# A change to a kernel

A Trainium2 kernel in Tile. Each change is traced through the code before it is run; then its result is given, and at the end why.

## The inputs

From the reference program:

~~~python
D_MODEL = 1024
BATCH = 1
SEQ = 512
DEPTH = 2
CHUNK = 64
Q_BLOCK = 128
N_MIXERS = 2
ATTN_HEADS = 8
ATTN_HEAD_DIM = 64
ATTN_WIDTH = ATTN_HEADS * 2 * ATTN_HEAD_DIM
ROPE_DIM = ATTN_HEAD_DIM // 4
ROPE_THETA = 500000.0
CONV_WIDTH = 3
CONV_CH = D_MODEL
D_FF = -(-8 * D_MODEL // (3 * 256)) * 256
ALPHA = (2 * DEPTH) ** 0.25
BETA = (8 * DEPTH) ** -0.25
N_ATTN_LAYERS = (DEPTH + 1) // 2
N_CONV_LAYERS = DEPTH // 2
LN_EPS = 1e-5
NEG_INF = -1e30
DEPTH_2 = 1
N_HEADS_ATTN = 8
N_KV_HEADS = 2
HEAD_DIM_ATTN = 64
ATTN_GROUP = N_HEADS_ATTN // N_KV_HEADS
WINDOW = 128
ATTN_BLOCK = WINDOW
N_REL_BUCKETS = 32
REL_MAX_DISTANCE = 128
N_HEADS_MLSTM = 4
HEAD_DIM_MLSTM = 128
MLSTM_CHUNK = 64
CONV_WIDTH_2 = 5
ATTN_Q_W = N_HEADS_ATTN * HEAD_DIM_ATTN
ATTN_KV_W = N_KV_HEADS * HEAD_DIM_ATTN
MLSTM_W = N_HEADS_MLSTM * HEAD_DIM_MLSTM
MLSTM_GATE_W = 2 * 2 * N_HEADS_MLSTM
MERGE_W = 2 * D_MODEL
D_IN_PROJ = sum(IN_SPLITS)
N_GROUPS = 4
EXPERTS_PER_GROUP = 8
TOP_K_EXPERT = 2
def setup_inputs(seed=0):
    out = dict(first_inputs(seed))
    for name, value in second_inputs(seed + 1).items():
        if name != "x":
            out[name + "_2"] = value
    return out
def setup_inputs(seed=0):
    import zlib
    import numpy as np
    out = dict(_drawn_inputs(seed))
    spreads = {}
    factors = {'attn_lambda_q2': 5.712,
     'attn_subln_g': 2.909,
     'norm1_g_2': 3.376,
     'attn_q_gain_2': 6.664,
     'attn_k_gain_2': 7.375,
     'attn_sink_2': 8.0,
     'mlstm_conv_b_2': 18.733,
     'mlstm_out_gain_2': 4.933,
     'merge_b_2': 7.072,
     'norm2_g_2': 2.704,
     'b_router_group_2': 3.343,
     'b_router_expert_2': 3.149}
    for name, (base, spread) in spreads.items():
        noise = np.random.default_rng([zlib.crc32(name.encode()), seed]).standard_normal(out[name].shape)
        drawn = base * np.exp(spread * noise) if base else spread * noise
        out[name] = __import__('jax').numpy.asarray(drawn.astype(out[name].dtype))
    for name, factor in factors.items():
        out[name] = (out[name] * factor).astype(out[name].dtype)
    return out
~~~

## The kernel

This version passes the check below. Parts that the changes do not touch are left out, as marked.

~~~python
import math
from contextlib import ExitStack
from itertools import chain, islice
import concourse.bass as bass
import concourse.tile as tile
from concourse import mybir
from concourse._compat import with_exitstack
F32 = mybir.dt.float32
F32R = mybir.dt.float32r
BF16 = mybir.dt.bfloat16
I32 = mybir.dt.int32
U32 = mybir.dt.uint32
# ... lines 13 to 18 left out
P = 128
T = 512
NT = T // P
D = 1024
KD = D // P
# ... lines 24 to 33 left out
def blocks_kernel(ctx: ExitStack, tc: tile.TileContext, a, out):
# ... lines 35 to 41 left out
    psum = ctx.enter_context(tc.tile_pool(name="psum", bufs=4, space=PSUM))
# ... lines 43 to 45 left out
    ring = dense.enter_context(tc.tile_pool(name="ring", bufs=2))
    def pbank(tag, name="pb"):
        return psum.tile([P, T], F32, tag=tag, name=name)
    def split(hi, lo, src):
        act.activation(hi, src, AF.Copy)
        dve.tensor_tensor(out=lo, in0=src, in1=hi.bitcast(F32), op=ALU.subtract)
    class Weights:
        def __init__(self):
            self.plan, self.raw, self.parts, self.n = [], {}, {}, 0
        def add(self, src, kt, cols, gain=None):
            self.plan.append((src, kt, cols, gain))
        def load(self, i):
            if i < len(self.plan) and i not in self.raw:
                src, kt, cols, gain = self.plan[i]
                raw = ring.tile([P, kt, cols], F32, tag="raw", name="raw")
                if callable(src):
                    src(raw)
                else:
                    for k0, k1 in ((0, kt // 2), (kt // 2, kt)) if i == 0 else ((0, kt),):
                        nc.sync.dma_start(raw[:, k0:k1], src[k0 * P:k1 * P].rearrange("(k p) c -> p k c", p=P))
                if gain is not None:
                    nc.gpsimd.tensor_tensor(out=raw, in0=raw, in1=gain().unsqueeze(2).to_broadcast([P, kt, cols]),
                                            op=ALU.mult)
                self.raw[i] = raw
        def prepare(self, i):
            if i < len(self.plan) and i not in self.parts:
                self.load(i)
# ... lines 73 to 76 left out
                for k0, k1 in ((0, hk), (hk, kt))[:kt]:
                    split(hi[:, k0:k1], lo[:, k0:k1], self.raw[i][:, k0:k1])
                self.parts[i] = (hi, lo)
        def get(self):
            i = self.n
            self.n += 1
            self.prepare(i)
            self.load(i + 1)
            self.prepare(i + 1)
            self.load(i + 2)
            return self.parts.pop(i)
    W = Weights()
    def weave(*streams):
        live = [[0, n, g] for g, n in streams]
        while live:
            e = min(live, key=lambda e: e[0] / e[1])
            e[0] += 1
            if next(e[2], live) is live:
                live.remove(e)
    def run(gen):
        for _ in gen:
            pass
    def mm3(ps, ah, al, bh, bl, start, stop):
        pe.matmul(ps, al, bh, start=start, stop=False)
        pe.matmul(ps, ah, bl, start=False, stop=False)
        pe.matmul(ps, ah, bh, start=False, stop=stop)
# ... lines 103 to 129 left out
    def to_T_half(xt, src, t, g):
        ps = psum.tile([P, 4, P], F32, tag="m", name="tp")
        for j in range(4):
            pe.transpose(ps[:, j, :], src[:, j * P:(j + 1) * P], ident)
        split(xt[0][:, 4 * g:4 * g + 4, t * P:(t + 1) * P],
              xt[1][:, 4 * g:4 * g + 4, t * P:(t + 1) * P], ps)
    def to_T(xt, src, t):
        for g in range(2):
            to_T_half(xt, src[:, g * 512:(g + 1) * 512], t, g)
    VEC = {}
    vecs = const.tile([P, P], F32, tag="vecs", name="vecs")
    def load_vectors(pool):
# ... lines 142 to 154 left out
        act.activation(vecs, vps, AF.Copy)
# ... lines 156 to 160 left out
    def make_bias(pool):
# ... lines 162 to 166 left out
        ps = pbank("m", "bps")
        pe.matmul(ps[0:8], tab, oh, start=True, stop=True)
        sb = pool.tile([8, T], F32, tag="pr1", name="sb")
        act.activation(sb, ps[0:8], AF.Copy)
        nc.gpsimd.dma_start(bias_dram, sb)
    class Norm:
        def __init__(self, g, b):
            self.g = lnp.tile([P, D], F32, tag="g", name="g")
            self.b = lnp.tile([P, D], F32, tag="b", name="b")
            nc.gpsimd.dma_start(self.g, bcast_rows(g, D))
            nc.gpsimd.dma_start(self.b, bcast_rows(b, D))
            self.sums = small.tile([P, NT, 2], F32, tag="lns", name="lns", bufs=2)
        def residual(self, t, half, ps):
            sl = X[:, t, half * 512:(half + 1) * 512]
            dve.scalar_tensor_tensor(out=sl, in0=sl, scalar=ALPHA, in1=ps, op0=ALU.mult, op1=ALU.add,
                                     accum_out=self.sums[:, t, half:half + 1])
            self.scr = ps
        def tile(self, t):
            x, s = X[:, t, :], self.sums[:, t]
            nm = small.tile([P, 2], F32, tag="lnm", name="lnm")
            for i, c in enumerate((HALF_MEAN, 1.0)):
                dve.tensor_scalar(out=nm[:, i:i + 1], in0=s[:, 0:1], scalar1=s[:, 1:2], scalar2=-c / D,
                                  op0=ALU.add, op1=ALU.mult)
            ss = small.tile([P, 2], F32, tag="nss", name="nss")
            for hh in range(2):
                act.activation(self.scr, x[:, hh * 512:(hh + 1) * 512], AF.Square, scale=HALF_MEAN,
                               bias=nm[:, 0:1], accum_out=ss[:, hh:hh + 1])
            dve.scalar_tensor_tensor(out=x, in0=x, scalar=nm[:, 1:2], in1=self.g, op0=ALU.add, op1=ALU.mult)
            rs = rms_scale(ss, LN_EPS)
            dve.scalar_tensor_tensor(out=x, in0=x, scalar=rs, in1=self.b, op0=ALU.mult, op1=ALU.add)
    HALF_MEAN = (0.5 / D) ** 0.5
    def rms_half(t, hh, ss, scr):
        act.activation(scr, X[:, t, hh * 512:(hh + 1) * 512], AF.Square, scale=HALF_MEAN,
                       accum_out=ss[:, hh:hh + 1])
    def rms_scale(ss, eps):
        h = small.tile([P, 1], F32, tag="ns1", name="ns1")
        dve.tensor_scalar(out=h, in0=ss[:, 0:1], scalar1=ss[:, 1:2], scalar2=0.5 * eps,
                          op0=ALU.add, op1=ALU.add)
        rs = small.tile([P, 1], F32, tag="nrs", name="nrs")
        newton(rs, h, 1)
        return rs
    def out_parts(nk):
        parts = [(k, min(4, nk - k)) for k in range(0, nk, 4)]
        return parts, (parts if len(parts) == 2 else [parts[-1]] + parts[:-1])
    def plan_out(w, nk, first=None):
        for half, pp in enumerate(out_parts(nk)):
            for k0, kt in (first if half == 0 and first else pp):
                W.add(w[k0 * P:(k0 + kt) * P, half * 512:(half + 1) * 512], kt, 512)
    def out_half0(kh, kl, nk, fin, first=None):
        banks = [None] * NT
        seen = 0
        for k0, kt in first or out_parts(nk)[0]:
            wh, wl = W.get()
            for t in range(NT):
                if banks[t] is None:
                    banks[t] = pbank("g", "po")
                for k in range(kt):
                    mm3(banks[t], kh[:, k0 + k, t * P:(t + 1) * P], kl[:, k0 + k, t * P:(t + 1) * P],
                        wh[:, k, :], wl[:, k, :], seen + k == 0, seen + k == nk - 1)
                if seen + kt == nk:
                    fin(t, 0, banks[t])
                yield
            seen += kt
    def out_half1(kh, kl, nk, fin, done):
        pp = out_parts(nk)[1]
        banks = [None] * NT
        seen = 0
        for k0, kt in pp[:-2]:
            wh, wl = W.get()
            for t in range(NT):
                if banks[t] is None:
                    banks[t] = pbank("g", "po")
                for k in range(kt):
                    mm3(banks[t], kh[:, k0 + k, t * P:(t + 1) * P], kl[:, k0 + k, t * P:(t + 1) * P],
                        wh[:, k, :], wl[:, k, :], seen + k == 0, False)
                yield
            seen += kt
        ws = [(k0, kt) + W.get() for k0, kt in pp[-2:]]
        for t in range(NT):
            if banks[t] is None:
                banks[t] = pbank("g", "po")
            s = seen
            for k0, kt, wh, wl in ws:
                for k in range(kt):
                    mm3(banks[t], kh[:, k0 + k, t * P:(t + 1) * P], kl[:, k0 + k, t * P:(t + 1) * P],
                        wh[:, k, :], wl[:, k, :], s == 0, s == nk - 1)
                    s += 1
# ... lines 254 to 259 stand in the diff
            for evac, (wh, wl) in zip(evacs, ws):
                ps = psum.tile([P, 256], F32, tag="g", name="pq")
                for k in range(KD):
                    mm3(ps, xt[0][:, k, t * P:(t + 1) * P], xt[1][:, k, t * P:(t + 1) * P],
                        wh[:, k, :], wl[:, k, :], k == 0, k == KD - 1)
                evac(t, ps)
                yield
# ... lines 267 to 284 stand in the diff
        load_xt(t)
    with tc.tile_pool(name="att", bufs=2, side="right", reuse_waits="tile") as ap_, \
            tc.tile_pool(name="att1", bufs=1, side="right", reuse_waits="tile") as a1:
        V = a1.tile([P, NT, D], F32, tag="V", name="V")
        oT = (a1.tile([P, KD, T], F32R, tag="oh", name="oh"), a1.tile([P, KD, T], F32R, tag="ol", name="ol"))
        plan_out(a["attn_w_o"][0], KD, WO_FIRST)
        def rotary(x):
            v = x.rearrange("p t (c e) -> p t c e", e=64)
            x1, x2 = v[:, :, :, 0:8], v[:, :, :, 8:16]
            cc = rope[:, 0].unsqueeze(2).to_broadcast([P, NT, 4, 8])
            ss = rope[:, 1].unsqueeze(2).to_broadcast([P, NT, 4, 8])
            tmp = ap_.tile([P, 4, NT * 4, 8], F32, tag="pr1", name="rt")
            tmp = [tmp[:, i].rearrange("p (t c) e -> p t c e", c=4) for i in range(4)]
            for o, i0, i1 in ((0, x1, cc), (1, x2, ss), (2, x2, cc), (3, x1, ss)):
                dve.tensor_tensor(out=tmp[o], in0=i0, in1=i1, op=ALU.mult)
# ... lines 300 to 313 stand in the diff
                pe.transpose(ps[:, t * P:(t + 1) * P], qk[n, h // 2][:, t, h % 2 * P:(h % 2 + 1) * P], ident)
            return ps
        def head_start(h):
            kT = ap_.tile([P, 2, T], F32R, tag="kT", name="kT")
            qT = ap_.tile([P, 2, 2, T], F32R, tag="qT", name="qT")
            up, down = slice(0, 64), slice(64, P)
            ps = head_turned("k", h)
            for c, rows in enumerate((up, down)):
                split(kT[up, c], kT[down, c], ps[rows])
            ps = head_turned("q", h)
            for c, rows in enumerate((up, down)):
                split(qT[up, c, 0], qT[down, c, 0], ps[rows])
                split(qT[down, c, 1], qT[up, c, 1], ps[rows])
            return dict(kT=kT, qT=qT, o=ap_.tile([P, NT, P], F32, tag="o", name="o"),
                        ss=ap_.tile([P, NT], F32, tag="ss", name="ss"))
        def head_scores(u):
            t, qT, kT = u["t"], u["qT"], u["kT"]
            nk = (t + 1) * P
            mx = small.tile([P, 2], F32, tag="mx", name="mx")
            sm = small.tile([P, 2], F32, tag="sm", name="sm")
            S = []
            for c in range(2):
                s = pbank("m", "sc")
                for i in (1, 0):
                    pe.matmul(s[:, :nk], qT[:, c, i, t * P:(t + 1) * P], kT[:, c, :nk], start=i == 1, stop=i == 0)
                dve.memset(s[0:64, nk - 64:nk], NEG)
                dve.reduce_max(out=mx[:, c:c + 1], in_=s[:, :nk], axis=AX.X)
                S.append(s)
            dve.tensor_scalar(out=mx, in0=mx, scalar1=-0.125, scalar2=None, op0=ALU.mult)
            pr = [ap_.tile([P, T], F32, tag=f"pr{c}", name="pr") for c in range(2)]
            for c in range(2):
                act.activation(pr[c][:, :nk], S[c][:, :nk], AF.Exp, bias=mx[:, c:c + 1], scale=0.125,
                               accum_out=sm[:, c:c + 1])
            rc = small.tile([P, 2], F32, tag="rc", name="rc")
            dve.reciprocal(rc, sm)
            cf = small.tile([P, 1], F32, tag="cf", name="cf")
            dve.scalar_tensor_tensor(out=cf, in0=sm[:, 0:1], scalar=nlam, in1=rc[:, 1:2],
                                     op0=ALU.mult, op1=ALU.mult)
            dve.scalar_tensor_tensor(out=pr[0][:, :nk], in0=pr[1][:, :nk], scalar=cf,
                                     in1=pr[0][:, :nk], op0=ALU.mult, op1=ALU.add)
            u["pr"], u["rc"] = pr[0], rc
        def head_turn(u):
            pr, t = u["pr"], u["t"]
            nk = (t + 1) * P
            pt = pbank("m", "pta")
            for b in range(t + 1):
                pe.transpose(pt[:, b * P:(b + 1) * P], pr[:, b * P:(b + 1) * P], ident)
            u["aT"] = ap_.tile([P, T], F32, tag="aT", name="aT", bufs=1)
            act.activation(u["aT"][:, :nk], pt[:, :nk], AF.Copy)
        def head_values(u):
            h, t, rc, o, ss, aT = (u[n] for n in ("h", "t", "rc", "o", "ss", "aT"))
            po = pbank("m", "pov")
            for b in range(t + 1):
                pe.matmul(po[:, :P], aT[:, b * P:(b + 1) * P], V[:, b, h * P:(h + 1) * P],
                          start=b == 0, stop=b == t)
            act.activation(o[:, t, :], po[:, :P], AF.Copy, scale=rc[:, 0:1])
            act.activation(po[:, P:2 * P], po[:, :P], AF.Square, scale=rc[:, 0:1], accum_out=ss[:, t:t + 1])
        def head_norm(u, t0, t1):
            o, ss = u["o"], u["ss"]
            rs = small.tile([P, NT], F32, tag="rs4", name="rs4")
            rsqrt(rs[:, t0:t1], ss[:, t0:t1], t1 - t0, LN_EPS, 1.0 / P)
            for t in range(t0, t1):
                dve.tensor_scalar(out=o[:, t, :], in0=o[:, t, :], scalar1=rs[:, t:t + 1], scalar2=None,
                                  op0=ALU.mult)
        def head_out(u, t0, t1):
            h, o, sl = u["h"], u["o"], slice(t0 * P, t1 * P)
            pt = pbank("m", "pto")
            for t in range(t0, t1):
                pe.transpose(pt[:, t * P:(t + 1) * P], o[:, t, :], ident)
            act.activation(oT[0][:, h, sl], pt[:, sl], AF.Copy, scale=gsub)
            dve.scalar_tensor_tensor(out=oT[1][:, h, sl], in0=pt[:, sl], scalar=gsub,
                                     in1=oT[0][:, h, sl].bitcast(F32), op0=ALU.mult, op1=ALU.subtract)
        def attend():
            units = [dict(h=h, t=t) for h in range(8) for t in range(NT)]
            n = len(units)
            heads = {0: head_start(0)}
            ends = {i: (0, NT) for i in range(NT - 1, n - 1, NT)} | {n - 2: (0, NT - 1), n - 1: (NT - 1, NT)}
            for i in range(n + 2):
                if i < n:
                    u = units[i]
                    h = u["h"]
                    u.update(heads[h])
                    head_scores(u)
                    if u["t"] == 2 and h + 1 < 8:
                        heads[h + 1] = head_start(h + 1)
                    yield
                if i > 1:
                    head_values(units[i - 2])
                    if i - 2 in ends:
                        head_norm(units[i - 2], *ends[i - 2])
                    yield
                if 0 < i <= n:
                    head_turn(units[i - 1])
                    yield
                if i - 3 in ends:
                    head_out(units[i - 3], *ends[i - 3])
            yield
            head_out(units[n - 1], *ends[n - 1])
        norm0 = Norm(a["ln1_g"][0], a["ln1_b"][0])
        gsub = a1.tile([P, 1], F32, tag="gsub", name="gsub")
        nc.sync.dma_start(gsub, a["attn_subln_g"].rearrange("a b -> b a"))
        rope = a1.tile([P, 2, NT, 8], F32, tag="rope", name="rope")
        nc.sync.dma_start(rope, a["c_rope"].rearrange("(t p) c e -> p c t e", p=P))
# ... lines 417 to 429 stand in the diff
        lam2 = a1.tile([P, 2], F32, tag="lam2", name="lam2")
        dve.reduce_sum(out=lam2, in_=lp, axis=AX.X)
        act.activation(lam2, lam2, AF.Exp)
        nlam = a1.tile([P, 1], F32, tag="nlam", name="nlam")
# ... lines 434 to 444 stand in the diff
        run(att)
        run(fill)
        xt = new_xt()
        def done0(t, xt=xt):
            norm0.tile(t)
            to_T(xt, X[:, t, :], t)
        run(out_half1(oT[0], oT[1], KD, norm0.residual, done0))
    def plan_cols(w, c0, n=256, gain=None):
        W.add(w[:, c0:c0 + n], KD, n, gain)
    def proj_T(xt, evac, nk=KD):
        wh, wl = W.get()
        for f in range(2):
            ps = pbank("g", "pT")
            for k in range(nk):
                mm3(ps, wh[:, k, f * P:(f + 1) * P], wl[:, k, f * P:(f + 1) * P],
                    xt[0][:, k], xt[1][:, k], k == 0, k == nk - 1)
            evac(f, ps)
            yield
    def proj_T_first(xt, *evacs):
        ws = [W.get() for _ in evacs]
        ps = [[pbank("g", "pT") for _ in range(2)] for _ in evacs]
        for h0, h1 in ((0, 256), (256, 512)):
            for c, (wh, wl) in enumerate(ws):
                for f in range(2):
                    for k in range(KD):
                        mm3(ps[c][f][:, h0:h1], wh[:, k, f * P:(f + 1) * P], wl[:, k, f * P:(f + 1) * P],
                            xt[0][:, k, h0:h1], xt[1][:, k, h0:h1], k == 0, k == KD - 1)
                    if h1 == 512:
                        evacs[c](f, ps[c][f])
    def plan_ffn(l):
        for c in range(KF // 2):
            plan_cols(a["ffn_w_gate"][l], 256 * c)
            plan_cols(a["ffn_w_up"][l], 256 * c)
        plan_out(a["ffn_w_down"][l], KF)
    def swiglu(l, xt, norm, done, prep=None):
        with tc.tile_pool(name="ffn", bufs=1, side="right", reuse_waits="tile") as fp, \
                tc.tile_pool(name="ffw", bufs=2, side="right", reuse_waits="tile") as fw:
            hh = fp.tile([P, KF, T], F32R, tag="hh", name="hh")
            hl = fp.tile([P, KF, T], F32R, tag="hl", name="hl")
            for c in range(KF // 2):
                sg = [fw.tile([P, T], F32, tag=f"sg{f}", name="sg", bufs=1) for f in range(2)]
                def gate(f, ps):
                    act.activation(sg[f], ps, AF.Silu)
                def up(f, ps):
                    dve.tensor_tensor(out=sg[f], in0=sg[f], in1=ps, op=ALU.mult)
                    split(hh[:, 2 * c + f, :], hl[:, 2 * c + f, :], sg[f])
                if c == 0:
                    proj_T_first(xt, gate, up)
                else:
                    run(proj_T(xt, gate))
                    run(proj_T(xt, up))
            if prep is not None:
                prep(fw)
            run(out_half0(hh, hl, KF, norm.residual))
            run(out_half1(hh, hl, KF, norm.residual, done))
    plan_ffn(0)
    norm1 = Norm(a["ln2_g"][0], a["ln2_b"][0])
    xn = new_xt()
    def done1(t, xt=xn):
        norm1.tile(t)
        to_T(xt, X[:, t, :], t)
    for c in range(4):
        for g in (1, 2, 0):
            plan_cols(a["conv_w_in"][0], 1024 * g + 256 * c)
    plan_out(a["conv_w_out"][0], KD)
    swiglu(0, xt, norm1, done1)
    xt = xn
    with tc.tile_pool(name="cnv", bufs=1, side="right", reuse_waits="tile") as cp, \
            tc.tile_pool(name="cnw", bufs=2, side="right", reuse_waits="tile") as cw:
        yT = (cp.tile([P, KD, T], F32R, tag="yh", name="yh"), cp.tile([P, KD, T], F32R, tag="yl", name="yl"))
        u = [cp.tile([P, T + 2], F32, tag=f"u{i}", name="u") for i in range(4)]
        for i in range(4):
            dve.memset(u[i][:, 0:2], 0.0)
        for c in range(4):
            cg = [cw.tile([P, T], F32, tag=f"cg{f}", name="cg") for f in range(2)]
            yy = [cw.tile([P, T], F32, tag=f"yy{f}", name="yy") for f in range(2)]
            def cgate(f, ps):
                act.activation(cg[f], ps, AF.Copy)
            def conv(f, ps):
                ch, uu, y = 2 * c + f, u[2 * (c % 2) + f], yy[f]
# ... lines 525 to 533 left out
            if c == 0:
                proj_T_first(xt, cgate, conv)
            else:
                run(proj_T(xt, cgate))
                run(proj_T(xt, conv))
            run(proj_T(xt, bgate))
        plan_ffn(1)
        norm2 = Norm(a["ln1_g"][1], a["ln1_b"][1])
        xt = new_xt()
        def done2(t, xt=xt):
            norm2.tile(t)
            to_T(xt, X[:, t, :], t)
        run(out_half0(yT[0], yT[1], KD, norm2.residual))
        run(out_half1(yT[0], yT[1], KD, norm2.residual, done2))
# ... lines 548 to 552 left out
    def done3(t, xt=h1):
# ... lines 554 to 560 left out
        for hh in range(2):
            y = pool.tile([P, 512], F32, tag=f"sg{hh}", name="h1", bufs=1)
            cs = slice(hh * 512, (hh + 1) * 512)
            act.activation(y, X[:, t, cs], AF.Copy, scale=rs)
            to_T_half(xt, y, t, hh)
    GATE_ROWS = ((0, 0), (32, 8), (64, 4), (96, 12))
    def gate_weights(dst):
        raw = ml.tile([P, KD, 16], F32, tag="gmr", name="gmr")
        nc.gpsimd.dma_start(raw, a["w_in_2"][0][:, 2816:2832].rearrange("(k p) c -> p k c", p=P))
        nc.gpsimd.memset(dst, 0.0)
        for col, src in GATE_ROWS:
            dve.tensor_copy(dst[:, :, col:col + 4], raw[:, :, src:src + 4])
    def plan_block2():
# ... lines 574 to 582 left out
        W.add(gate_weights, KD, P, norm1_gain)
        for c in range(2):
            cols(2304 + 256 * c)
        for i, wb in enumerate((a["w_branch_attn_2"][0], a["w_branch_mlstm_2"][0])):
            for c in range(4):
                cols(2832 + 1024 * i + 256 * c)
                W.add(wb[:, 256 * c:256 * c + 256], 4, 256)
# ... lines 590 to 594 left out
    swiglu(1, xt, norm3, done3, prep3)
    lnx.close()
    left = ctx.enter_context(ExitStack())
    ml = left.enter_context(tc.tile_pool(name="ml", bufs=1, side="right", reuse_waits="tile"))
# ... lines 599 to 611 left out
    for i, key in enumerate(("attn_q_gain_2", "attn_k_gain_2")):
# ... lines 613 to 636 left out
    def proj_attn():
        yield from proj_tm(h1, *[lambda t, ps, c=c: act.activation(qa[:, t, 256 * c:256 * c + 256], ps, AF.Copy)
                                 for c in range(2)])
        yield from proj_tm(h1, lambda t, ps: act.activation(kv[:, t, :], ps, AF.Copy))
# ... lines 641 to 647 left out
    def proj_qk_m():
        for c in range(4):
            def conv5(f, ps):
                ch = 2 * c + f
                x = cw_[f]
                act.activation(x[:, 2:T + 2], ps, AF.Copy)
# ... lines 654 to 662 left out
            yield from proj_T(h1, conv5)
    def proj_v_m():
        for c in range(2):
            yield from proj_tm(h1, lambda t, ps: act.activation(
                va_[:, t, 2 * c:2 * c + 2, 0:P], ps.rearrange("p (h e) -> p h e", e=P), AF.Copy))
    def proj_gates():
# ... lines 669 to 674 left out
        gh, gl = W.get()
        ps = pbank("g", "pgm")
        for k in range(KD):
            mm3(ps, gh[:, k], gl[:, k], h1[0][:, k, :], h1[1][:, k, :], k == 0, k == KD - 1)
        act.activation(grow, ps, AF.Identity, bias=gb_)
        yield
    def window_attn():
        up, down = slice(0, 64), slice(64, P)
        def turn(x):
            ps = pbank("m", "wt")
# ... lines 685 to 687 left out
        def parts(dst, rows_hi, rows_lo, ps, rows, i):
            gain = wgain[rows, i:i + 1]
            act.activation(dst[rows_hi], ps[rows], AF.Copy, scale=gain)
            dve.scalar_tensor_tensor(out=dst[rows_lo], in0=ps[rows], scalar=gain, in1=dst[rows_hi].bitcast(F32),
                                     op0=ALU.mult, op1=ALU.subtract)
        ps = turn(kv[:, :, 0:P])
        for g, rows in enumerate((up, down)):
            parts(kT[:, g, 0], up, down, ps, rows, 1)
            parts(kT[:, g, 1], down, up, ps, rows, 1)
        yield
        def queries(i):
            ps = turn(qa[:, :, i * P:(i + 1) * P])
            qT = w2.tile([P, 2, T], F32R, tag="qT", name="qT")
            for j, rows in enumerate((up, down)):
# ... lines 702 to 704 left out
        yield
        units = [dict(t=t, g=i // 2, i=i) for i in range(4) for t in range(NT)]
        for n in range(len(units) + 1):
            if n < len(units):
# ... lines 709 to 713 left out
                yield
            if n > 0:
                yield from window_values(units[n - 1])
    def window_scores(u):
# ... lines 718 to 722 left out
        for j in range(2):
            s = pbank("m", "ws")
# ... lines 725 to 742 left out
    def window_values(u):
# ... lines 744 to 746 left out
        for j in range(2):
            pt = pbank("m", "wpt")
# ... lines 749 to 751 left out
            act.activation(p_[:, :nb * P], pt[:, :nb * P], AF.Copy)
            pT.append(p_)
        yield
# ... lines 755 to 762 left out
        yield
    def branch_T(y, scales=None):
        for i in range(4):
            ps = pbank("m", "btp")
            for t in range(NT):
                pe.transpose(ps[:, t * P:(t + 1) * P], y[:, t, i * P:(i + 1) * P], ident)
            if scales is None:
                split(yT[0][:, i, :], yT[1][:, i, :], ps)
            else:
                act.activation(yT[0][:, i, :], ps, AF.Copy, scale=scales(i))
                dve.scalar_tensor_tensor(out=yT[1][:, i, :], in0=ps, scalar=scales(i),
                                         in1=yT[0][:, i, :].bitcast(F32), op0=ALU.mult, op1=ALU.subtract)
            yield
    run(proj_attn())
# ... lines 777 to 779 left out
    def gemms():
        yield from proj_qk_m()
        yield from proj_v_m()
        yield from proj_gates()
    weave((gemms(), 17), (window_attn(), 50))
    def proj_o():
        for c in range(2):
# ... lines 787 to 791 left out
            yield from proj_tm(h1, gate)
# ... lines 793 to 805 left out
    def gate_rows():
# ... lines 807 to 816 left out
        act.activation(lf, l[64:128], AF.Copy)
# ... lines 818 to 824 left out
        yield
# ... lines 826 to 849 left out
        yield
# ... lines 851 to 858 left out
        for n, (lo, hi) in enumerate(PAIRS):
# ... lines 860 to 862 left out
        yield
        ps = psum.tile([P, 2, NT, 64], F32, tag="m", name="gps")
# ... lines 865 to 867 left out
        act.activation(acol[:, 0:4, :], ps[:, 0], AF.Copy)
        act.activation(floor, ps[:, 1], AF.Exp, scale=-1.0)
        ps = psum.tile([P, 6, 64], F32, tag="m", name="gps2")
        for n in range(6):
            pe.transpose(ps[:, n, :], R[:, n, :], ident[:64, :64])
        act.activation(acol[:, 4:10, :], ps, AF.Copy)
        gp.close()
        yield
    def mlstm_head(h):
# ... lines 877 to 888 left out
        yield
        prev = None
        for i in range(NT + 1):
            if i < NT:
# ... lines 893 to 914 left out
                yield
            if prev is not None:
# ... lines 917 to 927 left out
                act.activation(hh[:, n, :], ov[:, 0, 0:P], AF.Copy, scale=den[:, 0:1])
# ... lines 929 to 932 left out
                yield
# ... lines 934 to 940 left out
        yield
    run(gate_rows())
# ... lines 943 to 946 left out
    def merge(i, out_cb):
        for c in range(4):
# ... lines 949 to 951 left out
            yield from proj_T(h1, gate)
            yield from proj_T(yT, lambda f, ps: out_cb(2 * c + f, tg[f], ps), nk=4)
    def merge_a(d, g, ps):
        dve.scalar_tensor_tensor(out=ua[:, d, :], in0=g, scalar=1.0, in1=ps, op0=ALU.add, op1=ALU.mult)
    def mlstm():
        for h in range(4):
            yield from mlstm_head(h)
    weave((merge(0, merge_a), 16), (mlstm(), 40))
    run(branch_T(om, lambda i: vec("mlstm_out_gain_2", i)))
# ... lines 961 to 969 left out
    run(merge(1, merge_m))
# ... lines 971 to 977 left out
    SLOTS = 64
# ... lines 979 to 981 left out
    RING = [("pcs", "piece")] * 6 + [("ring", t) for t in ("raw", "raw", "whi", "whi", "wlo", "wlo")] \
# ... lines 983 to 1046 left out
    def turn_half(t, hh):
        xT[t, hh] = r2.tile([P, 4, P], F32, tag="xT", name="xT", bufs=3)
        ps = psum.tile([P, 4, P], F32, tag="m", name="rtp")
        for j in range(4):
            pe.transpose(ps[:, j, :], X[:, t, (4 * hh + j) * P:(4 * hh + j + 1) * P], ident)
        act.activation(xT[t, hh], ps, AF.Copy)
# ... lines 1053 to 1081 left out
    GRP = 4
# ... lines 1083 to 1093 left out
    first = []
    def place(t):
# ... lines 1096 to 1100 left out
        if t == 0:
            first.extend(psum.tile([P, 2, GRP * SLOTS], F32, tag="g", name="fst") for _ in range(4))
        oh = groups[0][0]
        for d in range(KD):
            for part, h in enumerate((h2l, h2h)):
                pe.matmul(first[d // 2][:, d % 2], h[:, t, d * P:(d + 1) * P], oh[:, t],
                          start=t + part + d % 2 == 0, stop=t == NT - 1 and part == 1 and d % 2 == 1)
# ... lines 1108 to 1111 left out
    run(out_half0(uT[0], uT[1], KD, fin2))
    wo2 = [W.get() for _ in range(2)]
    for t in range(NT):
        ps = pbank("m", "po")
        for i, (wh, wl) in enumerate(wo2):
            for k in range(4):
                kk = 4 * i + k
                mm3(ps, uT[0][:, kk, t * P:(t + 1) * P], uT[1][:, kk, t * P:(t + 1) * P],
                    wh[:, k, :], wl[:, k, :], kk == 0, kk == KD - 1)
# ... lines 1121 to 1138 left out
    for i, ps in enumerate(first):
        act.activation(groups[0][1][:, 2 * i:2 * i + 2, :], ps, AF.Copy)
# ... lines 1141 to 1163 left out
    for i, s_ in enumerate((s1, s2)):
# ... lines 1165 to 1170 left out
    act.activation(tw3[:, :, :, 0], tok.unsqueeze(2).to_broadcast([P, NT, E_]), AF.Copy)
    act.activation(tw[:, :, 3 * E_:], tok.unsqueeze(2), AF.Copy)
# ... lines 1173 to 1179 left out
    def gather(oh, xg, n, d0, d1):
        per = T // n
        for d in range(d0, d1, per):
            ps = psum.tile([P, per, n], F32, tag="m", name="gat")
            for i in range(per):
                cs = slice((d + i) * P, (d + i + 1) * P)
                for t in range(NT):
                    for part, h in enumerate((h2l, h2h)):
                        pe.matmul(ps[:, i, :], h[:, t, cs], oh[:, t], start=t == 0 and part == 0,
                                  stop=t == NT - 1 and part == 1)
            act.activation(xg[:, d:d + per, :], ps, AF.Copy)
    LOW, HIGH = slice(0, 64), slice(64, 128)
    def slot_rows(n, oh, wt, idx, w):
        ps = psum.tile([SLOTS, n, 4], F32, tag="m", name="sr")
# ... lines 1194 to 1198 left out
        act.activation(w, ps[:, :, 1], AF.Copy)
# ... lines 1200 to 1208 left out
    def hidden(xs, pc_, w, s=None):
        gu = pbank("g", "gu")
# ... lines 1211 to 1214 left out
        s = x2.tile([SLOTS, T], F32, tag="s", name="s") if s is None else s
# ... lines 1216 to 1220 left out
    def turned(s):
        ps = psum.tile([P, 4, SLOTS], F32, tag="m", name="htp")
# ... lines 1223 to 1225 left out
        act.activation(hT, ps, AF.Copy)
        return hT
    def down(hT, pc_, idx):
        y = pbank("g", "y")
        for f in range(4):
            st = dict(start=f == 0, stop=f == 3)
            for c, rows in enumerate((LOW, HIGH)):
                pe.matmul(y[rows], hT[:, f, :], pc_[4 + f // 2][:, f % 2, c * 512:(c + 1) * 512], **st)
        yt = scr[LOW, next(turn) % 2, :]
        for c, rows in enumerate((LOW, HIGH)):
            act.activation(yt[:, c * 512:(c + 1) * 512], y[rows], AF.Copy)
# ... lines 1237 to 1245 left out
    def late_hidden(oh, wt, pc_):
        xr = scr[LOW, 2, :]
        for c in range(2):
            ps = pbank("m", "lg")
            for t in range(NT):
                for part, h in enumerate((h2l, h2h)):
                    pe.matmul(ps[LOW], oh[:, t], h[:, t, c * 512:(c + 1) * 512],
                              start=t == 0 and part == 0, stop=t == NT - 1 and part == 1)
            act.activation(xr[:, c * 512:(c + 1) * 512], ps[LOW], AF.Copy)
        slot_rows(1, lambda t, r: oh[:, t], wt, late_i, late_w)
        xg = scr[:, 3, 0:T].rearrange("p (k n) -> p k n", n=SLOTS)
        ps = psum.tile([P, KD, SLOTS], F32, tag="m", name="ltp")
        for k in range(KD):
            pe.transpose(ps[:, k, :], xr[:, k * P:(k + 1) * P], ident[:64, :64])
        act.activation(xg, ps, AF.Copy)
# ... lines 1261 to 1351 left out
def kernel(**inputs):
    import numpy as np
    import concourse.bacc as bacc
    from concourse.bass_utils import run_bass_kernel_spmd
# ... lines 1356 to 1364 left out
~~~

## The check

Each version is built for the chip and then run in the instruction-level simulator with its race detector on. The run must end, and the outputs must be finite and agree with the reference within bounds. A version can fail by a data race, a semaphore race, a deadlock, NaN or inf, wrong values, a read of memory that it has not written, or a refusal by the build. The simulator fills memory that was never written with NaN and refuses most reads of bytes that still belong to an earlier tile. Tile gives a tile its slot at its first write; tiles of one tag take their slots in the order in which the code first writes them, while other ready work may be reordered; a deadlock over slots is found when the kernel is built.

## Change 1, to the kernel above

~~~diff
--- before.py
+++ after.py
@@ -254,6 +254,25 @@
             fin(t, 1, banks[t])
             done(t)
             yield
+    def plan_wide(w):
+        for k0 in (0, 4):
+            W.add(w[k0 * P:(k0 + 4) * P], 4, 512)
+    def proj_wide(xt, evac):
+        banks = [None] * NT
+        def part(t, j, w):
+            if banks[t] is None:
+                banks[t] = pbank("g", "pq")
+            for k in range(4):
+                kk = 4 * j + k
+                mm3(banks[t], xt[0][:, kk, t * P:(t + 1) * P], xt[1][:, kk, t * P:(t + 1) * P],
+                    w[0][:, k, :], w[1][:, k, :], kk == 0, kk == KD - 1)
+            if j == 1:
+                evac(t, banks[t])
+        for j in range(2):
+            w = W.get()
+            for t in range(NT):
+                part(t, j, w)
+                yield
     def proj_tm(xt, *evacs):
         ws = [W.get() for _ in evacs]
         for t in range(NT):
@@ -267,18 +286,23 @@
     xt = new_xt()
     wq = a["attn_w_qkv"][0]
     def plan_v(c):
-        W.add(wq[:, 2048 + 256 * c:2304 + 256 * c], KD, 256)
+        plan_wide(wq[:, 2048 + 512 * c:2560 + 512 * c])
     def plan_qk(c):
-        W.add(wq[:, 256 * c:256 * c + 256], KD, 256)
-        W.add(wq[:, 1024 + 256 * c:1280 + 256 * c], KD, 256)
-    ATT_WEAVE = ((12, 21), (12, 24), (10, 21), (2, 9), (4, 9), (4, 12), (7, 2))
+        for k0 in (0, 4):
+            def load(raw, k0=k0):
+                for i in range(2):
+                    nc.sync.dma_start(raw[:, :, 256 * i:256 * i + 256],
+                                      wq[k0 * P:(k0 + 4) * P, 1024 * i + 256 * c:1024 * i + 256 * c + 256]
+                                      .rearrange("(k p) c -> p k c", p=P))
+            W.add(load, 4, 512)
+    ATT_WEAVE = ((8, 4), (8, 11), (8, 24), (8, 13), (8, 11), (4, 16), (4, 12), (4, 5), (3, 2))
     WO_FIRST = [(0, 4), (4, 2), (6, 1), (7, 1)]
+    plan_qk(0)
     plan_v(0)
-    for c in range(4):
-        plan_qk(c)
-        if c in (1, 2):
-            plan_v(c)
-    plan_v(3)
+    plan_qk(1)
+    plan_qk(2)
+    plan_v(1)
+    plan_qk(3)
     load_xt(0)
     W.load(0)
     for t in range(1, NT):
@@ -300,14 +324,18 @@
             dve.tensor_tensor(out=x1, in0=tmp[0], in1=tmp[1], op=ALU.subtract)
             dve.tensor_tensor(out=x2, in0=tmp[2], in1=tmp[3], op=ALU.add)
         def proj_v(c):
-            yield from proj_tm(xt, lambda t, ps: act.activation(V[:, t, 256 * c:256 * c + 256], ps, AF.Copy))
+            yield from proj_wide(xt, lambda t, ps: act.activation(V[:, t, 512 * c:512 * c + 512], ps, AF.Copy))
         qk = {}
         def proj_qk(pair):
-            for n in "qk":
-                x = ap_.tile([P, NT, 256], F32, tag=n, name=n, bufs=2 if n == "q" else 1)
-                yield from proj_tm(xt, lambda t, ps: act.activation(x[:, t, :], ps, AF.Copy))
-                rotary(x)
-                qk[n, pair] = x
+            x = {n: ap_.tile([P, NT, 256], F32, tag=n, name=n, bufs=2 if n == "q" else 1) for n in "qk"}
+            def evac(t, ps):
+                for i, n in enumerate("qk"):
+                    act.activation(x[n][:, t, :], ps[:, 256 * i:256 * i + 256], AF.Copy)
+                if t == NT - 1:
+                    for n in "qk":
+                        rotary(x[n])
+                        qk[n, pair] = x[n]
+            yield from proj_wide(xt, evac)
         def head_turned(n, h):
             ps = pbank("m", "pt" + n)
             for t in range(NT):
@@ -417,13 +445,12 @@
         lv = ap_.tile([P, 6, 64], F32, tag="pr1", name="lv")
         for i, n in enumerate(("q1", "k1", "q2", "k2")):
             nc.sync.dma_start(lv[:, i, :], bcast_rows(a["attn_lambda_" + n], 64))
-        first_v = proj_v(0)
+        first = proj_qk(0)
         for t in range(NT):
             split(xt[0][:, :, t * P:(t + 1) * P], xt[1][:, :, t * P:(t + 1) * P],
                   X[:, t, :].rearrange("p (k e) -> p k e", e=P))
             load_x(t)
-            next(first_v)
-        run(first_v)
+            next(first)
         act.mul(gsub, gsub, 1.0 - LAM_INIT)
         lp = lv[:, 4:6]
         dve.tensor_tensor(out=lp, in0=lv[:, 0:4:2, :], in1=lv[:, 1:4:2, :], op=ALU.mult)
@@ -434,11 +461,11 @@
         dve.tensor_tensor(out=nlam, in0=lam2[:, 1:2], in1=lam2[:, 0:1], op=ALU.subtract)
         dve.tensor_scalar(out=nlam, in0=nlam, scalar1=LAM_INIT, scalar2=None, op0=ALU.subtract)
         with tc.manual_schedule(engines={ET.PE}):
-            run(proj_qk(0))
+            run(first)
             load_vectors(ap_)
             make_bias(ap_)
         wo = out_half0(oT[0], oT[1], KD, norm0.residual, WO_FIRST)
-        fill = chain(proj_qk(1), proj_v(1), proj_qk(2), proj_v(2), proj_qk(3), proj_v(3), wo)
+        fill = chain(proj_v(0), proj_qk(1), proj_qk(2), proj_v(1), proj_qk(3), wo)
         att = attend()
         for parts, steps in ATT_WEAVE:
             weave((islice(fill, parts), parts), (islice(att, steps), steps))
~~~

### Trace

1. Hunks in diff order.
 - `plan_wide`/`proj_wide`: new; two weight parts of [128,4,512], four PSUM tiles of tag "g", each 512 fp32 wide.
 - `plan_v`, `plan_qk`: 512-column loads; `plan_qk` passes a callable that fills `raw` with two DMAs. Plan order becomes qk0, v0, qk1, qk2, v1, qk3.
 - `ATT_WEAVE`: nine rounds instead of seven.
 - `proj_v`, `proj_qk`: evacuate from wide banks; tiles "q" (bufs 2) and "k" (bufs 1) are made together.
 - `first_v` becomes `first = proj_qk(0)`: four steps in the load loop, the rest under `manual_schedule`.
 - `fill`: v0, qk1, qk2, v1, qk3, wo.

2. Do weight gets match the plan? The gets run qk0 (2), v0 (2), qk1 (2), qk2 (2), v1 (2), qk3 (2), then the four `WO_FIRST` parts from `plan_out`. The plan has that order. Part size is 4·512 = 2048 elements per partition, the same as 8·256, so the "raw" slots do not grow. In `load(0)` the branch `if callable(src)` is taken, and `raw[:, :, 256*i:256*i+256]` for i = 0, 1 covers all 512 columns. The "whi"/"wlo" allocation itself is left out.

3. Ring order at a get: `first` gets part 0, prepares part 1 and loads part 2. The second get prepares part 2, whose slot is that of part 0. The j = 0 loop has by then emitted all four t steps that read part 0, so that slot's readers come earlier in the code.

4. PSUM: one wide bank is 512·4 = 2048 bytes, one bank. Four accumulate at once in tag "g", which has bufs=4. `start` is kk == 0 and `stop` is kk == 7, with one group per bank, so clearing a whole bank, as the Trainium skill's page on PSUM describes for the first matmul, hurts no other group. The next projection's bank 0 waits only for evacuation of the earlier bank 0, emitted already.

5. The start: in the loop, `split(xt..t..)` precedes `next(first)`, which emits part(t, 0). So each of the four steps reads only its own finished columns. `run(first)` emits j = 1 with the evacuations; rotary then uses `rope`, loaded earlier. `lv` (tag "pr1") has its last reader before `run(first)`.

6. Numbering of `attend`. i = 0 gives step 1, i = 1 gives steps 2 and 3, and for 2 ≤ i ≤ 31 scores are step 3i−2, values 3i−1 and turn 3i. `head_start(h+1)` is step 12h+4. `head_out` of unit i−3 runs at the start of step 3i+1.

7. Are operands of the heads ready? Rounds end at steps 4, 15, 39, 52, 63, 79, 91, 96, 98.
 - Round 1 emits v0; the first `head_values` is step 5, in round 2.
 - `head_start(2)` is step 16; qk1 was emitted in round 2.
 - `head_start(4)` is step 40; qk2 was emitted in round 3.
 - `head_values` of head 4 starts at step 53 (i = 18); v1 was emitted in round 4.
 - `head_start(6)` is step 64; qk3 was emitted in round 5.

8. Tag "k" has one slot. In round 3 the first write of the pair-2 tile is fill item 5, at ratio 4/8. `head_start(3)`, which still reads pair 1, is step 28, att item 13, at ratio 12/24. The tie goes to fill, so the new tile's write comes first in the code. Is that a cycle? A tile's release depends on all its accessors, and the write waits for it. Step 28's transposes need tag "m" banks and pair 1, nothing from pair 2. The next "pr1" tile of the fill (rotary, item 8) follows step 28 in the code. Other ready work can pass, so no cycle appears.

9. Does `wo` read `oT` only after it is written? Each projection yields 8 times, so five rounds of 8 use exactly the 40 yields. `wo` items 1–4 use heads 0–3, items 5–8 heads 4–5, items 9–12 head 6 and items 13–16 head 7.
 - Round 6 starts after step 63; `head_out` of head 3 is in step 55.
 - Round 7 starts after step 79; `head_out` of head 5 (unit 23, i = 26) is at the start of step 79.
 - Round 8 starts after step 91; head 6 (unit 27, i = 30) is at the start of step 91.

10. Round 9 is (3, 2), with 96 steps done and items 13–15 to emit. The tail: i = 31 ends at step 93; i = 32 has values (94) and turn (95); i = 33 has values (96). On the 97th `next`, i−3 = 30 is in `ends`, so `head_out(units[30], 0, 3)` writes `oT[:, 7]` for t = 0..2. The 98th writes t = 3. `islice` does not advance its source past its count, so none of this happens in round 8.

11. `weave` picks `min(live, key=e[0]/e[1])`; both are 0/n and fill is first in the list. So item 13 is emitted before step 97: part (7, 1), t = 0, whose `mm3` takes `kh[:, 7, 0:128]` and `kl[:, 7, 0:128]`. Could another line have written these? `oT` is written only by `head_out` with h equal to the head, and head 7's entries are units 30 and 31. No.

12. Would a dependency still hold the matmul back? A read preceding the write in the code makes the write wait for the read. The old last round was (7, 2): its part-7 items started at ratio 4/7, after both att items (0 and 1/2), so it was sound. Item 14 (1/3) follows step 97, item 15 (2/3) follows 98, and item 16 is in `run(fill)`; only t = 0 is early.

13. Weighing: the step-8 tie only delays. Step 11 holds on every schedule, because the trace order fixes it: a matmul reads 128 columns of `oh`/`ol` for head 7 that no instruction has yet written. The expected first failure is that read of unwritten bytes; any NaN in the output would be its consequence.

Verdict before the run: it reads memory that it has not written, or goes out of bounds (chance of passing: 4 in 100).

### Result

The version read memory that it had not written, or went out of bounds.

~~~text
RuntimeError: Attempt to read data for sbuf tensor ol_97 (id: 14) accessed memory that's uninitialized
~~~

## Trying a fix

Step 11 found it. The message's `ol_97` is the `ol` tile, `oT[1]`; `mm3` multiplies `al` first, so the low half is named. Its 97 is a tile name suffix, not an attend step. Steps 1 to 10 leave no like slip in other rounds.

~~~diff
--- before.py
+++ after.py
@@ -296,5 +296,5 @@
                                       .rearrange("(k p) c -> p k c", p=P))
             W.add(load, 4, 512)
-    ATT_WEAVE = ((8, 4), (8, 11), (8, 24), (8, 13), (8, 11), (4, 16), (4, 12), (4, 5), (3, 2))
+    ATT_WEAVE = ((8, 4), (8, 11), (8, 24), (8, 13), (8, 11), (4, 16), (4, 12), (4, 6), (3, 1))
     WO_FIRST = [(0, 4), (4, 2), (6, 1), (7, 1)]
     plan_qk(0)
~~~

Round 8 now ends with step 97, which writes head 7 for t = 0 to 2 before round 9 emits items 13 to 15. Step 98 stays in round 9, and item 16 stays in `run(fill)`, after it. Totals remain 55 fill and 98 attend steps, with no new tile or slot. Items 9 to 12 still start after step 91. What remains is a hidden numerical or slot fault later in the run, which seems unlikely. Chance of passing: 91 in 100.

The patched version passed the check.

The pass confirms that the count of one step was the fault: 97 now precedes item 13 in the code. It cures the fault, since the reads of head 7 follow their writes by dependency; a chip did not run the patched version. All of the change's wide loads and banks stay. Item 13 loses its lead over step 97. By the ratios of `weave`, item 12 also loses its lead over step 96, and item 14 its lead over step 98; neither of those two is needed for the cure.

## Why change 1 failed

The deciding rule is that Tile tracks accesses in the order in which the code emits them: that order fixes which write a read sees, and a later write cannot feed an earlier read.

Before the change, the last round `(7, 2)` reached part 7 at ratio 4/7, after both attention steps. In the failing version, by the code, a chip would multiply whatever those unwritten bytes held into the first 128 rows; that was not run.

The trace in hindsight. The forecast of the failure was right, by the real cause. Step 11 decided it, resting on step 10's count of 96 steps before the last round. Recounted: the round ends 4, 15, 39, 52, 63, 79, 91, 96, 98 hold, the five rounds of 8 use 40 yields, and only t = 0 is early, since items 14 and 15 follow steps 97 and 98. The doubt of step 8 over the single "k" slot is settled by the patched version, which keeps the rounds `(8, 4), (8, 11), (8, 24)` and builds and runs. Step 2 set aside the "whi"/"wlo" allocation, which is left out; nothing in the verdict depends on it. The trace named no second fault, and none appeared.

To carry over. When a change re-deals interleaving counts between a producing and a consuming generator, count the producer's steps up to the one that holds the write (here in code after a `yield`), and check that this step is emitted before the first item that reads it, whether the two fall in one round or in different ones; within a round the ratios decide, and here a tie goes to the stream listed first.
